# A change to a kernel

A Trainium2 kernel in Tile. Each change is traced through the code before it is run; then its result is given, and at the end why.

## The inputs

From the reference program:

~~~python
D_MODEL = 1024
BATCH = 1
SEQ = 256
DEPTH = 1
HEAD_DIM = 64
DILATED_GROUPS = ((128, 1), (512, 4), (2048, 16))
N_DIL = len(DILATED_GROUPS)
HEADS_PER_GROUP = 8
N_ATTN_HEADS = N_DIL * HEADS_PER_GROUP
ATTN_WIDTH = N_ATTN_HEADS * HEAD_DIM
ATTN_OUT_WIDTH = HEADS_PER_GROUP * HEAD_DIM
ATTN_BLOCK = 128
N_REL_BUCKETS = 32
REL_MAX_DISTANCE = 2048
D_INNER = 2 * D_MODEL
SSM_HEAD_DIM = 64
N_SSM_HEADS = D_INNER // SSM_HEAD_DIM
N_SSM_GROUPS = 4
HEADS_PER_SSM_GROUP = N_SSM_HEADS // N_SSM_GROUPS
D_STATE = 128
CONV_WIDTH = 4
SSD_CHUNK = 128
XBC_WIDTH = D_INNER + 2 * N_SSM_GROUPS * D_STATE
N_BRANCHES = 2
D_FF = -(-8 * D_MODEL // (3 * 256)) * 256
IN_PROJ_WIDTH = 3 * ATTN_WIDTH + D_INNER + XBC_WIDTH + N_SSM_HEADS + N_BRANCHES * D_MODEL
EPS = 1e-6
DEPTH_2 = 4
GRID_W = 64
CTX_LEN = 256
N_MIXERS = 3
D_FF_2 = 4 * D_MODEL
GLA_HEADS = 4
GLA_KEY_DIM = D_MODEL // 2
GLA_VAL_DIM = D_MODEL
GLA_DK = GLA_KEY_DIM // GLA_HEADS
GLA_DV = GLA_VAL_DIM // GLA_HEADS
def setup_inputs(seed=0):
    out = dict(first_inputs(seed))
    for name, value in second_inputs(seed + 1).items():
        if name != "x":
            out[name + "_2"] = value
    return out
def setup_inputs(seed=0):
    import zlib
    import numpy as np
    out = dict(_drawn_inputs(seed))
    spreads = {}
    factors = {'norm1_w': 2.782,
     'conv_b': 3.427,
     'ssm_norm_w': 4.72,
     'norm2_w': 3.795,
     'g_norm_mix_2': 5.091,
     'g_norm_mlp_2': 3.401,
     'gla_b_g_2': 4.261,
     'gla_g_head_2': 8.0,
     'conv_b_pw1_2': 43.289,
     'conv_b_dw_2': 37.326,
     'conv_ln_g_2': 43.538,
     'conv_ln_b_2': 178.795,
     'conv_b_pw2_2': 64.0,
     'attn_g_q_2': 28.379,
     'attn_g_k_2': 25.991,
     'd_skip': 2.9}
    for name, (base, spread) in spreads.items():
        noise = np.random.default_rng([zlib.crc32(name.encode()), seed]).standard_normal(out[name].shape)
        drawn = base * np.exp(spread * noise) if base else spread * noise
        out[name] = __import__('jax').numpy.asarray(drawn.astype(out[name].dtype))
    for name, factor in factors.items():
        out[name] = (out[name] * factor).astype(out[name].dtype)
    return out
~~~

## The kernel

This version passes the check below. Parts that the changes do not touch are left out, as marked.

~~~python
import math
from contextlib import ExitStack
import numpy as np
import concourse.bass as bass
import concourse.tile as tile
from concourse import mybir
from concourse._compat import with_exitstack
FT = mybir.dt.float32
FR = mybir.dt.float32r
BF = mybir.dt.bfloat16
AF = mybir.ActivationFunctionType
OP = mybir.AluOpType
AX = mybir.AxisListType
P = 128
D = 1024
KD8 = D // P
S = 256
N_HEADS = 24
N_DIL = 3
DILS = (1, 4, 16)
HPG = 8
HD = 64
WIN = 128
N_BUCKETS = 32
REL_MAX = 2048
NEG = -1.0e30
BW = 384
SSM_H = 32
SSM_G = 4
NST = 128
D_FF = 2816
NFF = D_FF // P
EPS = 1e-6
DEPTH2 = 4
DFF2 = 4 * D
GLA_H = 4
RANK = 16
CHUNK = 64
CW = 31
CPAD = CW // 2
NQ = 6
O_Q, O_K, O_V, O_Z, O_X, O_B, O_C, O_DT, O_G = (
    0, 1536, 3072, 4608, 6656, 8704, 9216, 9728, 9760)
def _ar(a, b):
    return np.arange(a, b)
def _weights():
    u = []
    def cut(name, key, idx, rows, cols, kt, cw, tm=False):
        u.append((name, key, idx, rows, cols, kt, cw, tm))
# ... lines 50 to 103 left out
def _plan():
    plan, off = {}, 0
    for name, _, _, _, _, kt, cw, _ in _weights():
        plan.setdefault(name, []).append((off, kt, cw))
        off += P * kt * cw
    return plan, off
VECS = [("one", 1), ("eps", 1), ("onesrow", 1),
# ... lines 111 to 118 left out
NVEC = _o
ROWS = [("gh0", 256), ("gh1", 256), ("gq", 64), ("gqs", 64), ("gk", 64), ("gks", 64), ("c", 2048)]
# ... lines 121 to 124 left out
NROW = _o
CSTS = [("ident", 128), ("ones", 128), ("tri", 128), ("cumf", 128), ("cumb", 128), ("maskf", 128), ("maskb", 64),
# ... lines 127 to 131 left out
NCST = _o
def _constants():
    c = np.zeros((P, NCST), np.float32)
    def put(n, a):
        o, w = COFF[n]
        c[:, o:o + w] = a
# ... lines 138 to 168 left out
def _bucket(dist):
    half = N_BUCKETS // 2
    d_f = np.maximum(dist, 1).astype(np.float32)
    large = half + (np.log(d_f / np.float32(half)) / np.float32(math.log(REL_MAX / half))
                    * np.float32(N_BUCKETS - half)).astype(np.int32)
    return np.where(dist < half, dist, np.minimum(large, N_BUCKETS - 1))
def _layout(inp):
# ... lines 176 to 201 left out
    def put(n, a, rows=P):
        o, w = VOFF[n]
        vec[:rows, o:o + w] = a
# ... lines 205 to 207 left out
    ones = np.zeros((P, 1), np.float32)
    ones[RANK] = ones[32 + RANK] = 1.0
    put("onesrow", ones)
    put("norm1", fm(inp["norm1_w"][0]))
    put("norm2", fm(inp["norm2_w"][0]))
# ... lines 213 to 245 left out
    cst, hot = _constants()
    tok = lambda a: np.ascontiguousarray(a.T.reshape(KD8, P, S).transpose(1, 0, 2))
    x = inp["x"][0]
    wm = inp["w_mod_2"].reshape(4, D, 48, P).transpose(0, 2, 3, 1)
    return {"x": tok(x), "ctx": tok(inp["ctx_2"][0]), "wpk": wpk, "wmod": np.ascontiguousarray(wm),
            "vec": np.concatenate([vec, quad.reshape(P, -1)], 1), "row": row, "cst": cst, "hot": hot, "g2": g2}
class Ps:
    def __init__(self, t):
        self.t = t
        self.begun = set()
    def start(self, lo=0, hi=128):
        want = range(lo // 32, (hi + 31) // 32)
        new = [q for q in want if q not in self.begun]
        self.begun.update(new)
        assert len(new) in (0, len(want))
        return bool(new)
DIR = 6
NU, SHIFT = 3, (2, 5)
SSD = 2, 6, 8, 8
PO3, MI3 = 'hf', 1
WARM = 16, 12, 16, 24, 16
INI = (0, 2), (0, 2), (0, 4), (0, 4), (0, 0), (0, 0), (0, 0), (0, 0)
LNB, SUMS, LNG = 1, {6: (0, 1, 2, 3, 4, 5)}, (0xaa, 0xff)
FK, FA, FPE = 'k', 1, True
CACT = (1, 1), (0, 0), (0, 0)
WRAW, WHI, MRAW = 3, 5, 3
PEN = 0, 1, 1
MR, MATT = (1, 4, 1), 0
LQ, LV, PR, TS = 2, 2, 8, (0, 1, 2, 3)
MBE = 4, 0, 2, 0
MB1, MMLP, MEV, MGLA = 2, 0, 1, (0, 0, 0, 0, 8, 0, 0)
TAPS = [(2, 0, 11, 1)] + [(2, 0, 11, 0)] * 4 + [(2, 0, 11, 1), (4, 0, 5, 1), (6, 0, 1, 1)]
NCT, NDG, NUU = 4, 1, 1
LN, TH = "natural_log_exp_and_others", "exp_and_others"
SETS = {AF.Ln: (LN,), AF.Exp: (LN, TH), AF.Tanh: (TH,)}
@with_exitstack
def tile_blocks(ctx: ExitStack, tc: tile.TileContext, x, cx, wpk, wmod, vecd, rowd, cstd, hotd, g2d, out,
                stages=("b1", "l0", "l1", "l2", "l3")):
    nc = tc.nc
    plan, _ = _plan()
    PSUM = bass.MemoryType.PSUM
    V, A, T, G = nc.vector, nc.scalar, nc.tensor, nc.gpsimd
    glob = ctx.enter_context(tc.tile_pool(name="glob", bufs=1))
    ps_p = ctx.enter_context(tc.tile_pool(name="psum", bufs=1, space=PSUM))
    dr = ctx.enter_context(tc.tile_pool(name="dr", bufs=1, space=bass.MemoryType.DRAM))
    class Pool:
        def __init__(self, name, w=512):
            self.w = w
            self.cm = tc.tile_pool(name=name, bufs=1, reuse_waits="tile")
        def __enter__(self):
            self.p = self.cm.__enter__()
            self.n = {}
            return self
        def __exit__(self, *a):
            return self.cm.__exit__(*a)
        def tags(self, **n):
            self.n.update(n)
            return self
        def __call__(self, tag, shape, dt=FT, pad=None):
            return self.p.tile(shape, dt, name=tag, tag=tag, bufs=self.n[tag], padded_shape=pad)
    def ct(pool, n=512, tag="ct"):
        return pool(tag, [P, n], pad=[P, pool.w if tag == "ct" else n])
    def PL():
        return Ps(ps_p.tile([P, 512], FT, name="pl", tag="pl", bufs=3))
    def PA():
        return Ps(ps_p.tile([P, 512], FT, name="pa", tag="pa", bufs=5))
    def S0(n):
        return glob.tile([P, n], FT, name="s0", tag="s0", bufs=16, padded_shape=[P, 16])
    cst = glob.tile([P, COFF["cos"][0]], FT, name="cst")
    vec = glob.tile([P, NVEC], FT, name="vec")
    X = glob.tile([P, KD8, 512], FT, name="X")
    MOD = glob.tile([P, DEPTH2, 48, 2], FT, name="MOD")
    cs = glob.tile([P, 2, D], FT, name="cs")
    def vv(n, i=0, w=1):
        o = VOFF[n][0] + i
        return vec[:, o:o + w]
    def cc(n):
        o, w = COFF[n]
        return cst[:, o:o + w]
    ident, ones = cc("ident"), cc("ones")
    tab = {"cur": None, "load": None, "since": []}
    def order(a, b):
        tc.add_manual_dep(a, b.name, mybir.DependencyInfo(mybir.DependencyClass.NoSync, mybir.DependencyReason.DATA),
                          reason="table set")
    def act(out, in_, f, **kw):
        if f in SETS:
            if tab["cur"] not in SETS[f]:
                ld = A.preload_act_table_set(SETS[f][0]).ins
                for i in tab["since"]:
                    order(ld, i)
                tab.update(cur=SETS[f][0], load=ld, since=[])
            i = A.activation(out, in_, f, **kw).ins
            order(i, tab["load"])
            tab["since"].append(i)
        else:
            A.activation(out, in_, f, **kw)
    zero = glob.tile([P, P], BF, name="zero")
    V.memset(zero, 0.0)
    def warm(n, after=None):
        b = PA().t.rearrange("p (r i) -> p r i", r=4)
        for i in range(n):
            m = T.matmul(b, zero, zero[:, None, :].to_broadcast([P, 4, P]), start=True, stop=True).ins
            if after is not None:
                order(m, after)
    last_unit = [None]
    class Unit:
        def __init__(self, name, i, after=()):
            off, self.kt, self.cw = plan[name][i]
            n = self.kt * self.cw
            self.parts = []
            last_unit[0] = self
            for h in range(n // 1024):
                raw = glob.tile([P, 1024], FT, name="wraw", tag="wraw", bufs=WRAW)
                self.dma = nc.sync.dma_start(raw, bass.AP(tensor=wpk.tensor, offset=wpk.offset + off + h * 1024, ap=[[n, P], [1, 1024]])).ins
                hi = glob.tile([P, 1024], FR, name="whi", tag="whi", bufs=WHI)
                lo = glob.tile([P, 1024], FR, name="wlo", tag="wlo", bufs=WHI)
                i = A.copy(hi, raw).ins, V.tensor_tensor(lo, raw, hi, op=OP.subtract).ins
                for a, b in zip(i, after[h] if after and isinstance(after[0], tuple) else after):
                    if b is not None:
                        order(a, b)
                self.parts.append((hi, lo))
        def cols(self, o, n):
            hi, lo = self.parts[o // 1024]
            return hi[:, o % 1024:o % 1024 + n], lo[:, o % 1024:o % 1024 + n]
        def at(self, k, f):
            return self.cols((f * self.kt + k) * P, P)
        def row(self, k):
            return self.cols(k * self.cw, self.cw)
    def mm3(ps, o, a, b, stop):
        for i, (l, r) in enumerate(((a[0], b[0]), (a[0], b[1]), (a[1], b[0]))):
            T.matmul(o, l, r, start=ps.start(), stop=stop and i == 2)
    def split(src, hi, lo):
        A.copy(hi, src)
        return V.tensor_tensor(lo, src, hi, op=OP.subtract).ins
    class Acts:
        def __init__(self, n, tag):
            self.n, self.per, self.t, self.tag = n, 512 // n, {}, tag
        def at(self, k, c0=0, n=None):
            i = k // self.per
            if i not in self.t:
                self.t[i] = [glob.tile([P, self.per, self.n], FR, name=self.tag, tag=self.tag, bufs=16, padded_shape=[P, 512 // self.n, self.n])
                             for _ in range(2)]
            hi, lo = self.t[i]
            n = self.n if n is None else n
            return hi[:, k % self.per, c0:c0 + n], lo[:, k % self.per, c0:c0 + n]
    def H2():
        return glob.tile([P, 2, 256], FT, name="hA", tag="hA", bufs=16)
    def O2(shape, dt=FT):
        return glob.tile(shape, dt, name="oA", tag="oA", bufs=16)
    norm_end, hold = [], []
    def rstd_of(pool, ps, n, N, tag="ct"):
        y, vh, t, r = (ct(pool, N, tag) for _ in range(4))
        act(y, ps, AF.Ln, bias=vv("eps"), scale=1.0 / n)
        V.tensor_scalar(vh, ps, -0.5 / n, -0.5 * EPS, op0=OP.mult, op1=OP.add)
        act(y, y, AF.Exp, scale=-0.5)
        sq = A.activation(t, y, AF.Square).ins
        tab["since"].append(sq)
        V.tensor_tensor(t, t, vh, op=OP.mult)
        norm_end[:] = sq, V.scalar_tensor_tensor(r, t, 1.5, y, op0=OP.add, op1=OP.mult).ins
        return r
    def rstd_small(ss, n, w):
        y, vh, t, r = S0(w), S0(w), S0(w), S0(w)
        act(y, ss, AF.Ln, bias=vv("eps"), scale=1.0 / n)
        act(y, y, AF.Exp, scale=-0.5)
        V.tensor_scalar(vh, ss, -0.5 / n, -0.5 * EPS, op0=OP.mult, op1=OP.add)
        V.tensor_tensor(t, y, y, op=OP.mult)
        V.tensor_tensor(t, t, vh, op=OP.mult)
        V.scalar_tensor_tensor(r, t, 1.5, y, op0=OP.add, op1=OP.mult)
        return r
    def sumsq(pool, get, nk, N, pe=False, tag="ct", gain=None):
        acc = None
        ps = PA()
        for k in range(nk):
            q = ct(pool, N, tag)
            act(q, get(k), AF.Square, **({"scale": vv(gain, k)} if gain else {}))
            if pe:
                T.matmul(ps.t[:, :N], ones, q, start=k == 0, stop=k == nk - 1)
            elif k == nk - 1:
                if acc is not None:
                    T.matmul(ps.t[:, :N], ones, acc, start=True, stop=False)
                T.matmul(ps.t[:, :N], ones, q, start=acc is None, stop=True)
            elif acc is None:
                acc = q
            else:
                V.tensor_tensor(acc, acc, q, op=OP.add)
        return ps.t[:, :N]
    def norm_plain(pool, get, g, N, pe=False):
        r = rstd_of(pool, sumsq(pool, get, KD8, N, pe), D, N)
        warm(WARM[2])
        h = Acts(N, "hA")
        for k in range(KD8):
            f = ct(pool, N)
            V.scalar_tensor_tensor(f, get(k), vv(g, k), r, op0=OP.mult, op1=OP.mult)
            last = split(f, *h.at(k))
        hold[:] = [last]
        return h
    mod_state = {"i": 0, "after": None, "pool": None}
    mod_layers = [l for l in range(DEPTH2) if f"l{l}" in stages]
    def mod_step():
# ... lines 445 to 447 left out
        ld = nc.sync.dma_start(raw, wmod[l, f]).ins
        if mod_state["after"] is not None and i < MR[0]:
            order(ld, mod_state["after"])
        for s in range(2):
            m = V.scalar_tensor_tensor(pool("mj", [P, D], BF), raw, 0.5, cs[:, s], op0=OP.mult, op1=OP.mult,
# ... lines 453 to 460 left out
    def mod_steps(l, n):
        while n and l in mod_layers and mod_state["i"] < 48 * mod_layers.index(l) + 48:
            mod_step()
            n -= 1
    def mod_until(l, q):
        while mod_state["i"] < 48 * mod_layers.index(l) + q // 2 * 16 + 16:
            mod_step()
    def mod_in(pool, n):
        mod_state["pool"] = pool.tags(mr=n, mj=1)
    def residual(ps, k, gate, N):
        for s in range(N // 256):
            c = slice(s * 256, s * 256 + 256)
            V.scalar_tensor_tensor(X[:, k, c], ps[:, c], gate(k, s), X[:, k, c], op0=OP.mult, op1=OP.add)
    def fm2(name, i, a, outer="f", after=()):
        w = Unit(name, i, after)
        ps = PL()
        order_ = [(k, f) for k in range(w.kt) for f in range(2)]
        if outer == "f":
            order_.sort(key=lambda x: x[1])
        for k, f in order_:
            mm3(ps, ps.t[:, f * 256:f * 256 + 256], w.at(k, f), a.at(k), k == w.kt - 1 and f == 1)
        return ps.t.rearrange("p (f t) -> p f t", f=2)
    def head_bias(pool):
        ud = dr.tile([24, P, BW], FT, name="ud")
        wide = []
        for g in range(N_DIL):
# ... lines 487 to 493 left out
            rows = dr.tile([HPG, BW], FT, name=f"rows{g}")
            nc.scalar.dma_start(rows, u)
            wide.append((ud[g * HPG:(g + 1) * HPG], rows))
        def spread(after):
            for dst, rows in wide:
                i = nc.scalar.dma_start(dst, rows[:, None, :].to_broadcast([HPG, P, BW])).ins
                order(i, after)
        return ud, spread
    def decays(pool, h):
        w = Unit("dt", 0)
        ps = PL()
        for k in range(KD8):
            mm3(ps, ps.t[:, :256], w.at(k, 0), h.at(k), k == KD8 - 1)
        xd = glob.tile([32, 256], FT, name="xd")
        act(xd, ps.t[0:32, :256], AF.Identity, bias=vec[0:32, VOFF["dt_bias"][0]:VOFF["dt_bias"][0] + 1])
        tmv = glob.tile([P, 128], FT, name="tmv")
        lad = dr.tile([32, 256], FT, name="lad")
        return (lambda p: decay_sums(p, xd, lad, tmv), lad,
                tmv[:, 0:64].rearrange("p (c h) -> p c h", c=2), tmv[:, 64:128].rearrange("p (c h) -> p c h", c=2))
# ... lines 513 to 516 left out
        V.tensor_scalar(den, e, 2.0, None, op0=OP.add)
        V.reciprocal(den, den)
        V.tensor_tensor(z, e, den, op=OP.mult)
        V.tensor_tensor(z2, z, z, op=OP.mult)
# ... lines 521 to 524 left out
        V.tensor_tensor(pol, pol, z, op=OP.mult)
        V.scalar_tensor_tensor(e, xd, 0.0, pol, op0=OP.max, op1=OP.add)
# ... lines 527 to 533 left out
        ps = PA()
# ... lines 535 to 538 left out
    def attention(pool, h, ud, spread, ab, late):
# ... lines 540 to 550 left out
        def proj(name, dst, i):
            ps = fm2(name, i, h)
            t = O2([P, 2, 256]) if name == "q" else pool(name, [P, 2, 256])
            A.copy(t, ps)
            dst.append(t)
# ... lines 556 to 563 left out
        def load_bias(hh):
            bt = bts[hh] = pool("bt", [P, 3, 256])
            row = ud[hh]
            nc.gpsimd.dma_start(bt, bass.AP(tensor=row.tensor, offset=row.offset + 128, ap=[[BW - 1, P], [HPG * P * BW, 3], [1, 256]]))
        def logits(hh, qb):
# ... lines 569 to 574 left out
            L = pool("L1", [P, 768]) if qb else pool("L0", [P, 384])
# ... lines 576 to 586 left out
        def soft(L):
            nm, dn = S0(1), S0(1)
            V.tensor_reduce(nm, L, axis=AX.X, op=OP.max, negate=True)
            act(L, L, AF.Exp, bias=nm, accum_out=dn)
            V.reciprocal(dn, dn)
            V.tensor_scalar(L, L, dn, None, op0=OP.mult)
        def values(hh, qb, L):
# ... lines 594 to 598 left out
            PT = pool("P1", [P, 768]) if qb else pool("P0", [P, 384])
# ... lines 600 to 617 left out
        for n, (hh, qb) in enumerate(its):
# ... lines 619 to 624 left out
            L = logits(hh, qb)
# ... lines 626 to 631 left out
    def ssd(pool, h, lad, dt_tm, la_tm, ys):
        pool.tags(la=SSD[0], m=SSD[1], ct=SSD[2], c1=SSD[3], raw=2)
        c1 = lambda: ct(pool, 256, "c1")
        cw = glob.tile([P, 120], FT, name="cw")
# ... lines 636 to 650 left out
        for g in range(SSM_G):
# ... lines 652 to 690 left out
            pt = PA()
            T.matmul(pt.t, btm[:, 0, :], xde, start=True, stop=True)
            st = ct(pool)
            A.copy(st, pt.t)
            yg = [pool("ct", [P, 2, 256]) for _ in range(2)]
            for i in range(2):
# ... lines 697 to 699 left out
                M = []
                for c in range(2):
# ... lines 702 to 706 left out
                    V.tensor_tensor(m, m, btm[:, 1 + c, None, :].to_broadcast([P, 4, P]), op=OP.mult)
                    M.append(m)
                py = PA()
                for f in range(2):
                    for a in range(2):
                        j = f * 2 + a
                        x_ = slice((i * 4 + j) * HD, (i * 4 + j + 1) * HD)
                        o = py.t[a * 64:a * 64 + 64, f * 256:f * 256 + 256]
                        T.matmul(o[:, 0:P], xdt[0][:, x_], M[0][:, j, :], start=py.start(a * 64, a * 64 + 64), stop=False)
                        T.matmul(o[:, P:256], xdt[1][:, x_], M[1][:, j, :], start=False, stop=False)
                        T.matmul(o[:, P:256], st[:, x_], Ce[:, j, :], start=False, stop=f == 1)
                for f in range(2):
                    V.scalar_tensor_tensor(yg[i][:, f, :], xs[i][:, f, :], vv("d_skip", g * 4 + i * 2 + f),
                                           py.t[:, f * 256:f * 256 + 256], op0=OP.mult, op1=OP.add)
                V.scalar_tensor_tensor(yg[i], yg[i], 0.5, zt[i], op0=OP.mult, op1=OP.mult)
            rs = rstd_of(pool, sumsq(pool, lambda k: yg[k // 2][:, k % 2, :], 4, 256, tag="c1"), 512, 256, "c1")
            for f in range(4):
                t = c1()
                V.scalar_tensor_tensor(t, yg[f // 2][:, f % 2, :], vv("ssm_norm", g * 4 + f), rs, op0=OP.mult, op1=OP.mult)
                split(t, *ys.at(g * 4 + f))
    def open_nt():
        nt[0] = ctx.enter_context(Pool("nt", 256)).tags(ct=8)
    def block1(early, final):
        with Pool("b1a") as pool:
            pool.tags(ct=10, hot=3, u=3)
            h = norm_plain(pool, lambda k: X[:, k, 0:256], "norm1", 256)
            ud, spread = head_bias(pool)
            late, lad, dt_tm, la_tm = decays(pool, h)
        ab = Acts(256, "oA")
        with Pool("b1b") as pool:
            attention(pool, h, ud, spread, ab, late)
        with Pool("b1c") as pool:
            mg = [X[:, 2 * i:2 * i + 2, 256:512] for i in range(4)]
            w = None
            for i in range(4):
# ... lines 742 to 749 left out
                V.scalar_tensor_tensor(mg[i], mg[i], 1.0, pb.t.rearrange("p (f t) -> p f t", f=2), op0=OP.add, op1=OP.mult)
            ys = Acts(256, "oA")
            ssd(pool, h, lad, dt_tm, la_tm, ys)
        with Pool("b1e") as pool:
            pool.tags(ct=4)
            mod_in(pool, MBE[0])
            sgs = []
            for i in range(4):
                ps = fm2("g1", i, h)
                sg = pool("ct", [P, 2, 256])
                act(sg, ps, AF.Tanh, scale=0.5)
                sgs.append(sg)
                mod_steps(0, MBE[1])
            mh = Acts(256, "hA")
            for i in range(4):
                sg = sgs[i]
# ... lines 766 to 785 left out
        with Pool("b1d", 256) as pool:
# ... lines 787 to 791 left out
            def ffo(i, a):
                w = Unit("fo", i)
                for f in range(8):
                    b = acc[f // 2]
                    for k in range(2):
                        mm3(b, b.t[:, (f % 2) * 256:(f % 2) * 256 + 256], w.at(k, f), a.at(k),
                            i == NFF // 2 - 1 and k == 1 and f % 2 == 1)
            for i in range(NFF // 2):
                a = Acts(256, "oA")
                for j in range(2):
                    ps = fm2("fi", 2 * i + j, h, "f" if i or j else FK, norm_end if FA and j and not i else ())
                    sg = ct(pool, 256)
                    act(sg, ps[:, 0, :], AF.Tanh, scale=0.5)
                    V.scalar_tensor_tensor(sg, sg, 1.0, ps[:, 0, :], op0=OP.add, op1=OP.mult)
                    V.scalar_tensor_tensor(sg, ps[:, 1, :], 0.5, sg, op0=OP.mult, op1=OP.mult)
                    split(sg, *a.at(j))
                if prev is not None:
                    ffo(i - 1, prev)
                    mod_steps(0, MB1)
# ... lines 811 to 813 left out
            for i in range(4):
                V.tensor_tensor(X[:, 2 * i:2 * i + 2, 0:256], acc[i].t.rearrange("p (f t) -> p f t", f=2),
                                X[:, 2 * i:2 * i + 2, 0:256], op=OP.add)
            s1 = sumsq(pool, lat, KD8, 256)
            s2 = sumsq(pool, lat, KD8, 256, True, gain="final")
            final(rstd_of(nt[0], s1, D, 256), s2)
    def norm_stats(pool, gm, s, pre, pe):
        c = slice(s * 256, s * 256 + 256)
        get = lambda k: X[:, k, c]
        if not pre:
            return rstd_of(pool, sumsq(pool, get, KD8, 256, pe), D, 256), lambda k: gm[:, 2 * k + s:2 * k + s + 1]
        gain, rs, s2 = pre
        t, r = ct(pool, 256), ct(pool, 256)
        act(t, rs, AF.Square)
        V.tensor_tensor(t, s2, t, op=OP.mult)
        r2 = rstd_of(pool, t, D, 256)
        V.tensor_tensor(r, r2, rs, op=OP.mult)
        gg = S0(8)
        o = VOFF[gain][0]
        V.tensor_tensor(gg, gm.rearrange("p (k s) -> p k s", s=2)[:, :, s], vec[:, o:o + 8], op=OP.mult)
        return r, lambda k: gg[:, k:k + 1]
    def norm_mod(pool, l, part, stats, s, h, pre=None):
        c = slice(s * 256, s * 256 + 256)
        r, g = stats
        for k in range(KD8):
            f = ct(pool, 256)
            hi, lo = h.at(k, s * 256, 256)
            sh = MOD[:, l, part * 24 + k, s:s + 1]
            V.scalar_tensor_tensor(f, X[:, k, c], g(k), r, op0=OP.mult, op1=OP.mult)
            act(hi, f, AF.Identity, bias=sh)
            V.scalar_tensor_tensor(lo, f, sh, hi, op0=OP.add, op1=OP.subtract)
        for k in range(KD8 if pre else 0):
            V.scalar_tensor_tensor(X[:, k, c], X[:, k, c], vv(pre[0], k), pre[1], op0=OP.mult, op1=OP.mult)
    class Norm:
        def __init__(self, l, part, N):
            self.l, self.part, self.h, self.gm = l, part, Acts(N, "hA"), None
        def stats(self, s, pool, pre=None):
            if self.gm is None:
                self.gm = S0(16)
                o = VOFF["g_mlp" if self.part else "g_mix"][0] + self.l * 8
                V.scalar_tensor_tensor(self.gm.rearrange("p (k s) -> p k s", s=2), MOD[:, self.l, self.part * 24 + 8:self.part * 24 + 16, :], 1.0,
                                       vec[:, o:o + 8, None].to_broadcast([P, 8, 2]), op0=OP.add, op1=OP.mult)
            st = norm_stats(pool, self.gm, s, pre, PEN[s if self.h.n == 512 else 2])
            if self.h.n == 256:
                warm(WARM[1])
            return lambda: norm_mod(pool, self.l, self.part, st, s, self.h, pre)
        def __call__(self, s, pool=None):
            self.stats(s, pool or nt[0])()
    nt = [None]
    def lin(name, i, h, N, bank=PL, after=()):
        w = Unit(name, i, after)
        for f in range(2):
            ps = bank()
            n = N[f] if isinstance(N, tuple) else N
            for k in range(w.kt):
                mm3(ps, ps.t[:, :n], w.at(k, f), h.at(k, 0, n), k == w.kt - 1)
            yield f, ps.t[:, :n]
    def stag(ws, h, s, outer, fs=(0, 1), bank=PL):
        ps = [bank() for _ in ws]
        order_ = [(k, i, j) for k in range(ws[0].kt) for i in range(len(ws)) for j in range(len(fs))]
        if outer == "f":
            order_.sort(key=lambda x: x[1:])
        elif outer == "h":
            order_.sort(key=lambda x: (x[0] > 5, *x[1:]))
        for k, i, j in order_:
            w, b = ws[i], ps[i]
            mm3(b, b.t[:, j * 256:j * 256 + 256], w.at(k, fs[j]), h.at(k, s * 256, 256), k == w.kt - 1 and j == len(fs) - 1)
        return [b.t for b in ps]
    def res1(ps, k, g, l, s):
        c = slice(s * 256, s * 256 + 256)
        V.scalar_tensor_tensor(X[:, k, c], ps, MOD[:, l, g + k, s:s + 1], X[:, k, c], op0=OP.mult, op1=OP.add)
    def project_out(l, name, h, N, hook, stagger=False):
        mod_until(l, 4)
        if stagger:
            ws = [Unit(name, i, stagger[2 * i:2 * i + 2]) for i in (0, 1)]
            for s in range(2):
                for i, ps in enumerate(stag(ws, h, s, "kf"[s])):
                    for f in range(2):
                        res1(ps[:, f * 256:f * 256 + 256], 2 * i + f, 16, l, s)
        for i in range(0 if stagger or N == 256 else 2):
            for f, ps in lin(name, i, h, N):
                for s in range(2):
                    res1(ps[:, s * 256:s * 256 + 256], 2 * i + f, 16, l, s)
        if N == 512:
            ws = [Unit(name, i, stagger[2 * i:2 * i + 2] if stagger else ()) for i in (2, 3)]
            for s in range(2):
                for i, ps in enumerate(stag(ws, h, s, "f")):
                    for f in range(2):
                        res1(ps[:, f * 256:f * 256 + 256], 4 + 2 * i + f, 16, l, s)
                hook(s)
        else:
            for p in range(2):
                ws = [Unit(name, 2 * p + i) for i in range(2)]
                for i, ps in enumerate(stag(ws, h, 0, PO3[p])):
                    for f in range(2):
                        res1(ps[:, f * 256:f * 256 + 256], 4 * p + 2 * i + f, 16, l, 0)
            hook(0)
    def mlp(l, N, h, hook):
        with Pool(f"mlp{l}") as pool:
            mod_in(pool, MR[1])
            mlp_in(l, N, h, hook, pool.tags(ct=8))
    def mlp_in(l, N, h, hook, pool):
        def square(ps, n):
            r, m = ct(pool, n), ct(pool, n)
            act(r, ps, AF.Relu)
            V.scalar_tensor_tensor(m, ps, 0.0, r, op0=OP.max, op1=OP.mult)
            return m
        def into(s):
            a = Acts(N, "oA")
            if s == 0 and N == 512:
                ws = [Unit(f"l{l}mi", i) for i in range(2)]
                for t in range(2):
                    for i, ps in enumerate(stag(ws, h, t, "kf"[t])):
                        m = square(ps, 512)
                        for f in range(2):
                            split(m[:, f * 256:f * 256 + 256], *a.at(2 * i + f, t * 256, 256))
                return a
            for i in range(2):
                for f, ps in lin(f"l{l}mi", 2 * s + i, h, N, after=norm_end[:] if MI3 and i and not s else ()):
                    split(square(ps, N), *a.at(2 * i + f))
            return a
        def outof(s, a):
            if s == 7 and N == 512:
                ws = [Unit(f"l{l}mo", 2 * s + c) for c in range(2)]
                for t in range(2):
                    for c in range(2):
                        for f2 in range(2):
                            ps, = stag(ws[c:c + 1], a, t, "f", (2 * f2, 2 * f2 + 1), PA)
                            for f in range(2):
                                res1(ps[:, f * 256:f * 256 + 256], c * 4 + f2 * 2 + f, 40, l, t)
                    hook(t)
                return
            for c in range(2):
                w = Unit(f"l{l}mo", 2 * s + c)
                for f in range(4):
                    ps = PA()
                    for k in range(4):
                        mm3(ps, ps.t[:, :N], w.at(k, f), a.at(k), k == 3)
                    if s >= MMLP and (c * 4 + f) % MEV == 0:
                        mod_steps(l + 1, 1)
                    for t in range(N // 256):
                        res1(ps.t[:, t * 256:t * 256 + 256], c * 4 + f, 40, l, t)
                if s == 7:
                    nc.sync.dma_start(out[:, c * 4:c * 4 + 4], X[:, c * 4:c * 4 + 4, 0:out.shape[2]])
        prev = None
        for s in range(8):
            a = into(s)
            if prev is not None:
                outof(s - 1, prev)
            prev = a
        hook(None)
        outof(7, prev)
    def gla(l, last, h, streams, hook, pending):
        with Pool(f"gla{l}") as pool:
            mod_in(pool, MR[2])
            gla_in(l, last, h, streams, hook, pending, pool.tags(q=2, k=2, v=3, sr=3, ct=8, st=5, gh=1))
    def gla_in(l, last, h, streams, hook, pending, pool):
        j = l // 3
        mods = lambda i: mod_steps(l, MGLA[i])
        NO = 256 if last else 512
        nt_ = NO // P
        gh = pool("gh", [P, 256])
        nc.sync.dma_start(gh, bass.AP(tensor=rowd.tensor, offset=rowd.offset + ROFF[f"gh{j}"][0], ap=[[0, P], [1, 256]]))
        V.tensor_scalar(gh, gh, 0.5, None, op0=OP.mult)
# ... lines 978 to 980 left out
        def qk_put(q, kk, f, ps, c):
            if f == 0:
                A.activation(q[:, c], ps, AF.Copy, scale=128.0 ** -0.5)
            else:
                A.copy(kk[:, c], ps)
        def qk(hd):
            q, kk = pool("q", [P, NO], pad=[P, 512]), pool("k", [P, 512])
            for f, ps in lin(f"l{l}qk", hd, h, (NO, 512)):
                qk_put(q, kk, f, ps, slice(0, ps.shape[1]))
            return q, kk
        def tokens(w, t2):
            ps = PL()
            for t in range(2):
                for k in range(KD8):
                    mm3(ps, ps.t[:, t * 256:t * 256 + 256], h.at(k, (t2 + t) * P, P), w.row(k), k == KD8 - 1 and t == 1)
            return ps.t
        def put_v(p):
            v = pool("v", [P, 2, 256])
            A.copy(v.rearrange("p t e -> p (t e)"), p)
            return v
        def put_r(p):
            o = pool("sr", [P, 2, 256])
            o2 = o.rearrange("p t e -> p (t e)")
            act(o2, p, AF.Tanh, scale=0.5)
            V.scalar_tensor_tensor(o2, o2, 1.0, p, op0=OP.add, op1=OP.mult)
            V.tensor_tensor(o, o, gh[:, None, :].to_broadcast([P, 2, 256]), op=OP.mult)
            return o
# ... lines 1008 to 1010 left out
        for s in streams:
            c = slice(s * 256, s * 256 + 256)
            fs = (1,) if last and s else (0, 1)
            ps, = stag([wq], h, s, "k" if s == streams[0] else "f", fs)
            for i, f in enumerate(fs):
                qk_put(*nxt, f, ps[:, i * 256:i * 256 + 256], c)
            ps = PL()
            for k in range(KD8):
                mm3(ps, ps.t[:, 0:256], wg.at(k, 0), h.at(k, s * 256, 256), k == KD8 - 1)
            act(h1[:, c], ps.t[0:64, 0:256], AF.Identity, bias=vec[0:64, VOFF["onesrow"][0]:VOFF["onesrow"][0] + 1])
# ... lines 1021 to 1024 left out
        for hd in range(GLA_H):
            for d in range(2):
# ... lines 1027 to 1031 left out
                m = gates[hd, d] = glob.tile([P, 512], FT, name="oA", tag="oA", bufs=16)
# ... lines 1033 to 1049 left out
    def gla_head(l, hd, nt_, pool, q, kk, v, sr, gates, om, next_qk, mods):
# ... lines 1051 to 1054 left out
        mid, last = [], []
# ... lines 1056 to 1109 left out
        def add(t, l_, r_):
            todo[t] -= 1
            o = 1 - t % 2
            T.matmul(at(t), l_, r_, start=pos[t // 2].start(), stop=todo[t] == 0 and todo[t - t % 2 + o] == 0)
# ... lines 1114 to 1153 left out
        return nxt
    def conformer(l, h, hook):
        with Pool(f"conv{l}") as pool:
            conformer_in(l, h, hook, pool.tags(ct=NCT, u=NU, acc=8, hw=1, dg=NDG, wq=1, half=1, U=NUU, D4=1))
    def conformer_in(l, h, hook, pool):
        N = 512
# ... lines 1160 to 1164 left out
        UW = 512 + 3 * CPAD
# ... lines 1166 to 1174 left out
        acc, last7 = [], []
        at = lambda k: acc[k]
        def glu(i, pa, pg, dst, ns):
            n = ns * 256
            sg, av = ct(pool, n), ct(pool, n)
            act(sg, pg, AF.Tanh, bias=bg[:, i:i + 1], scale=0.5)
            act(av, pa, AF.Identity, bias=vv("b_pw1", i))
            V.scalar_tensor_tensor(dst, sg.rearrange("p (s t) -> p s t", s=ns), 1.0,
                                   av.rearrange("p (s t) -> p s t", s=ns), op0=OP.add, op1=OP.mult)
# ... lines 1184 to 1187 left out
        def taps(i):
# ... lines 1189 to 1192 left out
            if nq:
                L = 256 + CPAD + 256 + 4 * (nq - 1)
                U = pool("U", [P, 4, L], pad=[P, 4, 512 + CPAD + 4 * (NQ - 1)])
# ... lines 1196 to 1231 left out
        pd, p2, part, summed = [], [], [], []
        def shift():
            pm_ = PA().t
            for k in range(SHIFT[0]):
                T.matmul(pm_, ones, at(k), start=k == 0, stop=k == SHIFT[0] - 1)
            A.activation(sh, pm_, AF.Copy, scale=-1.0 / (SHIFT[0] * P))
# ... lines 1238 to 1287 left out
        ds, rs, ends = [], [], []
        def stats(s):
            d, q = ct(nt[0], 256), ct(nt[0], 256)
            A.activation(d, pd[0][:, cs_[s]], AF.Copy, scale=1.0 / D)
            act(q, d, AF.Square)
            V.scalar_tensor_tensor(q, p2[0][:, cs_[s]], 1.0 / D, q, op0=OP.mult, op1=OP.subtract)
            rs.append(rstd_of(pool, q, 1, 256))
            ends.extend(norm_end)
            ds.append(d)
# ... lines 1297 to 1312 left out
        at_ = None, *last7, *ends
        project_out(l, f"l{l}p2", u2, N, hook, [tuple(at_[j] for j in x) for x in INI])
    def gqa(l, h, hook):
        N = 512
        with Pool(f"gqa{l}") as pool:
            pool.tags(k=4, v=2, rope=1, g4=1, cs=1)
            qf = [[O2([P, 512], FR) for _ in range(2)] for _ in range(8)]
            kf = [[pool("k", [P, 512], FR) for _ in range(2)] for _ in range(2)]
            vt = [pool("v", [P, 2, 256]) for _ in range(2)]
            with Pool(f"gqp{l}") as p2:
                gqa_project(l, h, pool, p2.tags(ct=7), qf, kf, vt)
            om = Acts(N, "oA")
            with Pool(f"gqs{l}") as p2:
                gqa_attend(p2.tags(pr=PR, PT=4), qf, kf, vt, om)
            project_out(l, f"l{l}o", om, N, hook)
    def gqa_project(l, h, pool, p2, qf, kf, vt):
        rope = pool("rope", [P, 2, 2, 128])
# ... lines 1330 to 1339 left out
        def heads(src, i, s):
            hh = lambda: p2("ct", [P, 2, 4, 64])
            f3 = lambda a: a.rearrange("p t h e -> p (t h) e")
            s3 = src.rearrange("p (h e) -> p h e", h=8)
            sq, xn = hh(), hh()
            act(f3(sq), s3, AF.Square)
            ss = S0(8)
            V.tensor_reduce(ss, f3(sq), axis=AX.X, op=OP.add)
            rs = rstd_small(ss, 64, 8)
            V.tensor_tensor(f3(xn), s3, rs[:, :, None].to_broadcast([P, 8, 64]), op=OP.mult)
            if s == 0:
                o, y = hh(), hh()
                C, R = (rope[:, i, c, :].rearrange("p (t e) -> p t e", t=2)[:, :, None, :] for c in range(2))
                V.tensor_tensor(o, xn, C.to_broadcast([P, 2, 4, 64]), op=OP.mult)
                V.tensor_tensor(y[:, :, :, 0:32], xn[:, :, :, 32:64], R[:, :, :, 0:32].to_broadcast([P, 2, 4, 32]), op=OP.mult)
                V.tensor_tensor(y[:, :, :, 32:64], xn[:, :, :, 0:32], R[:, :, :, 32:64].to_broadcast([P, 2, 4, 32]), op=OP.mult)
                V.tensor_tensor(o, o, y, op=OP.add)
                return o
            V.tensor_tensor(f3(xn), f3(xn), g4[:, i * 128:i * 128 + 64][:, None, :].to_broadcast([P, 8, 64]), op=OP.mult)
            return xn
        def part(w, c, s):
            ps = PL()
            for t in range(2):
                for k in range(KD8):
                    mm3(ps, ps.t[:, t * 256:t * 256 + 256], h.at(k, (2 * s + t) * P, P), w.row(k), k == KD8 - 1 and t == 1)
            if c == 5:
                A.copy(vt[s].rearrange("p t e -> p (t e)"), ps.t)
                return
            return heads(ps.t, c // 4, s).rearrange("p t h e -> p t (h e)")
        def turn(o, c, s):
            pt = PA()
            for f in range(2):
                for t in range(2):
                    T.transpose(pt.t[:, f * 256 + t * P:f * 256 + t * P + P], o[:, t, f * P:f * P + P], ident)
            for f in range(2):
                dst = kf[f] if c == 4 else qf[c * 2 + f]
                split(pt.t[:, f * 256:f * 256 + 256], *(d[:, s * 256:s * 256 + 256] for d in dst))
        ws = {c: Unit(f"l{l}qkv", c) for c in (4, 5)}
        todo = []
        for c, s in [(4, 0), (5, 0), (4, 1), (5, 1)] + [(c, s) for c in range(4) for s in range(2)]:
            if c not in ws:
                ws[c] = Unit(f"l{l}qkv", c)
            o = part(ws[c], c, s)
            if len(todo) == 2:
                turn(*todo.pop(0))
            if o is not None:
                todo.append((o, c, s))
        warm(WARM[4])
        for x_ in todo:
            turn(*x_)
    def gqa_attend(pool, qf, kf, vt, om):
        PTs, pos = {}, {}
        def logits(ft, t):
            nk, k0 = (512, 0) if t < 2 else (256, 256)
            ps = [PA() for _ in range(2)]
            q = [[x[a * 64:a * 64 + 64, t * P:t * P + P] for x in qf[ft]] for a in range(2)]
            k = [[x[a * 64:a * 64 + 64, k0:k0 + nk] for x in kf[ft // 4]] for a in range(2)]
            for i, (l, r) in enumerate(((0, 0), (0, 1), (1, 0))):
                for a in range(2):
                    T.matmul(ps[a].t[:, :nk], q[a][l], k[a][r], start=i == 0, stop=i == 2)
            return [b.t[:, :nk] for b in ps]
        def soft(pss):
            nm, dn = S0(2), S0(2)
            out = []
            for a, ps in enumerate(pss):
                V.tensor_reduce(nm[:, a:a + 1], ps, axis=AX.X, op=OP.max, negate=True)
                pr = pool("pr", [P, ps.shape[1]], pad=[P, 512])
                act(pr, ps, AF.Exp, bias=nm[:, a:a + 1], accum_out=dn[:, a:a + 1])
                out.append(pr)
            V.reciprocal(dn, dn)
            for a, pr in enumerate(out):
                G.tensor_scalar(pr, pr, dn[:, a:a + 1], None, op0=OP.mult)
            return out
        def values(ft, t, prs):
            nk = prs[0].shape[1]
            for a, pr in enumerate(prs):
# ... lines 1416 to 1419 left out
                PT = PTs[ft, a] if t < 2 else PTs[ft, a][1]
# ... lines 1421 to 1425 left out
        def final(ft):
            po = PA()
            for c, nb in ((0, 4), (1, 2)):
                for b in range(nb):
                    for a in range(2):
                        r0 = a * 64
                        vc = (2 * (ft // 4) + a) * 64
                        kb = b if c == 0 else 2 + b
                        T.matmul(po.t[r0:r0 + 64, c * 256:c * 256 + 256], vt[kb // 2][:, kb % 2, vc:vc + 64], PTs[ft, a][c][:, b, :],
                                 start=po.start(r0, r0 + 64), stop=c == 1 and b == nb - 1)
            split(po.t, *om.at(ft))
        its = [(ft, t) for ft in range(8) for t in TS]
        lq = [logits(*it) for it in its[:LQ]]
        prev = []
        def rest():
            it = prev.pop(0)
            values(*it)
            if it[1] == TS[-1]:
                final(it[0])
# ... lines 1445 to 1455 left out
    if "b1" in stages:
        for k in range(0, KD8, 2):
            (nc.scalar if k % 4 else nc.sync).dma_start(X[:, k:k + 2, 0:256], x[:, k:k + 2])
    else:
# ... lines 1460 to 1462 left out
    def conditions(th_):
        o = ROFF["c"][0]
        nc.scalar.dma_start(cs.rearrange("p s d -> p (s d)"), bass.AP(tensor=rowd.tensor, offset=rowd.offset + o, ap=[[0, P], [1, 2 * D]]))
        for s in range(2):
            for i in range(2):
                c, th = cs[:, s, i * 512:i * 512 + 512], th_()
                act(th, c, AF.Tanh, scale=0.5)
                V.scalar_tensor_tensor(c, th, 1.0, c, op0=OP.add, op1=OP.mult)
    layers = [l for l in range(DEPTH2) if f"l{l}" in stages]
    nxt = Norm(layers[0], 0, 512) if layers else None
    def early(pool):
        if nxt:
            mod_until(layers[0], 1)
            nxt(1, pool)
    pending = []
    def final(rs, s2):
        if nxt:
            pending.append(nxt.stats(0, nt[0], ("final", rs, s2)))
        else:
            for k in range(KD8):
                V.scalar_tensor_tensor(X[:, k, 0:256], X[:, k, 0:256], vv("final", k), rs, op0=OP.mult, op1=OP.mult)
    if "b1" in stages:
        block1(early, final)
    else:
        conditions(lambda: O2([P, 512]))
        nc.scalar.dma_start(X[:, :, 256:512], cx)
        open_nt()
    if layers:
        if "b1" not in stages:
            with Pool("mods") as pool:
                mod_in(pool, 4)
                mod_until(layers[0], 5)
            nxt(1)
            nxt(0)
    for i, l in enumerate(layers):
        last = l == DEPTH2 - 1
        mid = Norm(l, 1, 256 if last else 512)
        if l % 3 == 0:
            gla(l, last, nxt.h, (1, 0) if i == 0 else (0, 1), mid, pending)
        elif l % 3 == 1:
            conformer(l, nxt.h, mid)
        else:
            gqa(l, nxt.h, mid)
        if i + 1 < len(layers):
            after = Norm(layers[i + 1], 0, 512)
            def hook(s, l2=layers[i + 1], n=after):
                if s is None:
                    mod_until(l2, 1)
                else:
                    n(s)
        else:
            after, hook = None, lambda s: None
        mlp(l, 256 if last else 512, mid.h, hook)
        nxt = after
    if f"l{DEPTH2 - 1}" not in stages:
        nc.sync.dma_start(out, X[:, :, 0:out.shape[2]])
_ORDER = ["x", "ctx", "wpk", "wmod", "vec", "row", "cst", "hot", "g2"]
def kernel(**inputs):
    import concourse.bacc as _bacc
    import concourse.tile as _tile
    from concourse.bass_utils import run_bass_kernel_spmd as _run
    lay = _layout({k: np.asarray(v) for k, v in inputs.items()})
    nc = _bacc.Bacc("TRN2", target_bir_lowering=False, num_devices=1)
    arrays, args = {}, []
    for n in _ORDER:
        a = np.ascontiguousarray(lay[n])
        arrays[f"in_{n}_dram"] = a
        args.append(nc.dram_tensor(f"in_{n}_dram", a.shape, mybir.dt.from_np(a.dtype), kind="ExternalInput").ap())
    args.append(nc.dram_tensor("out_0_dram", (P, KD8, S), FT, kind="ExternalOutput").ap())
# ... lines 1532 to 1537 left out
~~~

## The check

Each version is built for the chip and then run in the instruction-level simulator with its race detector on. The run must end, and the outputs must be finite and agree with the reference within bounds. A version can fail by a data race, a semaphore race, a deadlock, NaN or inf, wrong values, a read of memory that it has not written, or a refusal by the build. The simulator fills memory that was never written with NaN and refuses most reads of bytes that still belong to an earlier tile. Tile gives a tile its slot at its first write; tiles of one tag take their slots in the order in which the code first writes them, while other ready work may be reordered; a deadlock over slots is found when the kernel is built. The race detector takes semaphore waits and drains, with what follows from them, as order. Queue order serves between TensorE's matmuls and transposes, except in the row-tile case below; on another engine it does not order a compute instruction's write after an earlier compute instruction's read, whatever the distance. It also counts as data races, when nothing orders them, two engines on one PSUM bank and 32-partition quadrant, reads included; two matmuls from different row tiles of one tiling mode into one bank and quadrant; and two Pool instructions in which different Q7 cores both read or both write the same 16 partitions, the cores being counted from each operand's start partition. A wait on an engine's compute instruction covers its earlier compute instructions. Most reads of SBUF or PSUM bytes last written under another tensor's name are refused, padding included.

## Change 1, to the kernel above

~~~diff
--- before.py
+++ after.py
@@ -260,6 +260,7 @@
         assert len(new) in (0, len(want))
         return bool(new)
 DIR = 6
+LATE = 7
 NU, SHIFT = 3, (2, 5)
 SSD = 2, 6, 8, 8
 PO3, MI3 = 'hf', 1
@@ -393,8 +394,10 @@
     def O2(shape, dt=FT):
         return glob.tile(shape, dt, name="oA", tag="oA", bufs=16)
     norm_end, hold = [], []
-    def rstd_of(pool, ps, n, N, tag="ct"):
-        y, vh, t, r = (ct(pool, N, tag) for _ in range(4))
+    def rstd_of(pool, ps, n, N, tag="ct", r=None):
+        y, vh, t = (ct(pool, N, tag) for _ in range(3))
+        if r is None:
+            r = ct(pool, N, tag)
         act(y, ps, AF.Ln, bias=vv("eps"), scale=1.0 / n)
         V.tensor_scalar(vh, ps, -0.5 / n, -0.5 * EPS, op0=OP.mult, op1=OP.add)
         act(y, y, AF.Exp, scale=-0.5)
@@ -429,6 +432,10 @@
             else:
                 V.tensor_tensor(acc, acc, q, op=OP.add)
         return ps.t[:, :N]
+    late = []
+    def run_late():
+        while late:
+            late.pop(0)()
     def norm_plain(pool, get, g, N, pe=False):
         r = rstd_of(pool, sumsq(pool, get, KD8, N, pe), D, N)
         warm(WARM[2])
@@ -725,7 +732,7 @@
                 V.scalar_tensor_tensor(t, yg[f // 2][:, f % 2, :], vv("ssm_norm", g * 4 + f), rs, op0=OP.mult, op1=OP.mult)
                 split(t, *ys.at(g * 4 + f))
     def open_nt():
-        nt[0] = ctx.enter_context(Pool("nt", 256)).tags(ct=8)
+        nt[0] = ctx.enter_context(Pool("nt", 256)).tags(ct=6, sq=2)
     def block1(early, final):
         with Pool("b1a") as pool:
             pool.tags(ct=10, hot=3, u=3)
@@ -846,13 +853,32 @@
             V.scalar_tensor_tensor(X[:, k, c], X[:, k, c], vv(pre[0], k), pre[1], op0=OP.mult, op1=OP.mult)
     class Norm:
         def __init__(self, l, part, N):
-            self.l, self.part, self.h, self.gm = l, part, Acts(N, "hA"), None
-        def stats(self, s, pool, pre=None):
+            self.l, self.part, self.h, self.gm, self.acc = l, part, Acts(N, "hA"), None, {}
+        def gains(self):
             if self.gm is None:
                 self.gm = S0(16)
                 o = VOFF["g_mlp" if self.part else "g_mix"][0] + self.l * 8
                 V.scalar_tensor_tensor(self.gm.rearrange("p (k s) -> p k s", s=2), MOD[:, self.l, self.part * 24 + 8:self.part * 24 + 16, :], 1.0,
                                        vec[:, o:o + 8, None].to_broadcast([P, 8, 2]), op0=OP.add, op1=OP.mult)
+        def square(self, k, s):
+            x_ = X[:, k, s * 256:s * 256 + 256]
+            if s not in self.acc:
+                self.acc[s] = ct(nt[0], 256, "sq")
+                act(self.acc[s], x_, AF.Square)
+                return
+            q = ct(nt[0], 256)
+            act(q, x_, AF.Square)
+            V.tensor_tensor(self.acc[s], self.acc[s], q, op=OP.add)
+        def put_off(self, s):
+            self.gains()
+            def rest():
+                ps = PA().t[:, :256]
+                T.matmul(ps, ones, self.acc[s], start=True, stop=True)
+                r = rstd_of(nt[0], ps, D, 256, r=self.acc[s])
+                norm_mod(nt[0], self.l, self.part, (r, lambda k: self.gm[:, 2 * k + s:2 * k + s + 1]), s, self.h)
+            late.append(rest)
+        def stats(self, s, pool, pre=None):
+            self.gains()
             st = norm_stats(pool, self.gm, s, pre, PEN[s if self.h.n == 512 else 2])
             if self.h.n == 256:
                 warm(WARM[1])
@@ -875,13 +901,17 @@
             order_.sort(key=lambda x: x[1:])
         elif outer == "h":
             order_.sort(key=lambda x: (x[0] > 5, *x[1:]))
-        for k, i, j in order_:
+        for n, (k, i, j) in enumerate(order_):
+            if n == LATE:
+                run_late()
             w, b = ws[i], ps[i]
             mm3(b, b.t[:, j * 256:j * 256 + 256], w.at(k, fs[j]), h.at(k, s * 256, 256), k == w.kt - 1 and j == len(fs) - 1)
         return [b.t for b in ps]
-    def res1(ps, k, g, l, s):
+    def res1(ps, k, g, l, s, norm=None):
         c = slice(s * 256, s * 256 + 256)
         V.scalar_tensor_tensor(X[:, k, c], ps, MOD[:, l, g + k, s:s + 1], X[:, k, c], op0=OP.mult, op1=OP.add)
+        if norm is not None:
+            norm.square(k, s)
     def project_out(l, name, h, N, hook, stagger=False):
         mod_until(l, 4)
         if stagger:
@@ -889,18 +919,18 @@
             for s in range(2):
                 for i, ps in enumerate(stag(ws, h, s, "kf"[s])):
                     for f in range(2):
-                        res1(ps[:, f * 256:f * 256 + 256], 2 * i + f, 16, l, s)
+                        res1(ps[:, f * 256:f * 256 + 256], 2 * i + f, 16, l, s, hook)
         for i in range(0 if stagger or N == 256 else 2):
             for f, ps in lin(name, i, h, N):
                 for s in range(2):
-                    res1(ps[:, s * 256:s * 256 + 256], 2 * i + f, 16, l, s)
+                    res1(ps[:, s * 256:s * 256 + 256], 2 * i + f, 16, l, s, hook)
         if N == 512:
             ws = [Unit(name, i, stagger[2 * i:2 * i + 2] if stagger else ()) for i in (2, 3)]
             for s in range(2):
                 for i, ps in enumerate(stag(ws, h, s, "f")):
                     for f in range(2):
-                        res1(ps[:, f * 256:f * 256 + 256], 4 + 2 * i + f, 16, l, s)
-                hook(s)
+                        res1(ps[:, f * 256:f * 256 + 256], 4 + 2 * i + f, 16, l, s, hook)
+                hook.put_off(s)
         else:
             for p in range(2):
                 ws = [Unit(name, 2 * p + i) for i in range(2)]
@@ -940,8 +970,8 @@
                         for f2 in range(2):
                             ps, = stag(ws[c:c + 1], a, t, "f", (2 * f2, 2 * f2 + 1), PA)
                             for f in range(2):
-                                res1(ps[:, f * 256:f * 256 + 256], c * 4 + f2 * 2 + f, 40, l, t)
-                    hook(t)
+                                res1(ps[:, f * 256:f * 256 + 256], c * 4 + f2 * 2 + f, 40, l, t, hook)
+                    hook.put_off(t)
                 return
             for c in range(2):
                 w = Unit(f"l{l}mo", 2 * s + c)
@@ -961,7 +991,8 @@
             if prev is not None:
                 outof(s - 1, prev)
             prev = a
-        hook(None)
+        if hook is not None:
+            mod_until(hook.l, 1)
         outof(7, prev)
     def gla(l, last, h, streams, hook, pending):
         with Pool(f"gla{l}") as pool:
@@ -1361,6 +1392,8 @@
             ps = PL()
             for t in range(2):
                 for k in range(KD8):
+                    if t * KD8 + k == LATE:
+                        run_late()
                     mm3(ps, ps.t[:, t * 256:t * 256 + 256], h.at(k, (2 * s + t) * P, P), w.row(k), k == KD8 - 1 and t == 1)
             if c == 5:
                 A.copy(vt[s].rearrange("p t e -> p (t e)"), ps.t)
@@ -1505,14 +1538,9 @@
             gqa(l, nxt.h, mid)
         if i + 1 < len(layers):
             after = Norm(layers[i + 1], 0, 512)
-            def hook(s, l2=layers[i + 1], n=after):
-                if s is None:
-                    mod_until(l2, 1)
-                else:
-                    n(s)
         else:
-            after, hook = None, lambda s: None
-        mlp(l, 256 if last else 512, mid.h, hook)
+            after = None
+        mlp(l, 256 if last else 512, mid.h, after)
         nxt = after
     if f"l{DEPTH2 - 1}" not in stages:
         nc.sync.dma_start(out, X[:, :, 0:out.shape[2]])
~~~

### Trace

1. Hunks in order.
 - `LATE = 7`, a constant.
 - `rstd_of` may take its result tile from the caller.
 - `late` list and `run_late()`.
 - `open_nt`: tag `ct` 8 to 6, new tag `sq` 2, all [P, 256] fp32.
 - `Norm`: `acc` dict, `gains`, `square` (SBUF `sq`, `ct`), `put_off` (one `pa` bank, `ct`, `hA`).
 - `stag`: `run_late()` at trip 7. `res1`: optional `norm.square`.
 - `project_out`: passes `hook` to `res1`, uses `hook.put_off(s)` for N=512.
 - `outof(7)`: the same. `mlp_in`: `mod_until(hook.l, 1)`.
 - `part` of gqa: `run_late()` at t*8+k == 7.
 - The driver passes `after` (a Norm or None) in place of the closure.

2. Names. `block1` assigns `late` from `decays`; that is local to `block1`, and `attention` takes its own parameter. `put_off` and `run_late` see the list in `tile_blocks`. `put_off(s)` binds `s` as an argument, so the lambda over `self.gm` indexes the right stream. No collision in the printed lines.

3. Tag `ct` of `nt` with 6 slots: can `sumsq` still run when `acc` is the first `q` and seven more follow? A ring would stall on the seventh tile. The passing code settles how slots are handed out: at ct=8, `sumsq` takes 0 to 7, `rstd_of` 8 to 11, and the eight `f` tiles of `norm_mod` are 12 to 19. In a ring, tile 19 would need the slot of `r` (11), which the same instruction reads. That code builds, so any released slot serves. With 6 slots, acc plus one or two `q` fit. For l=3's `mid`, `PEN[2]` is 1, and each `q` goes after its matmul.

4. Conformer `stats`. After s=0, `d0` stays live in `nt`; `r0` lies in the conformer's own `pool`, which `rstd_of` is given. For s=1: `d1`, `q1` make 1+2 = 3. `vh` reads `q1` last, so `q1` is then released: `d0 d1` = 2. In the conformer's `pool`, with `NCT` = 4, the multiply by `vh` frees `vh`, then `r1` takes its slot: `r0 y t r1` = 4. Exactly full in that `pool`, no cycle. Afterwards two are held in `nt` and four are free. Lines 1297 to 1312, which consume `ds` and `rs`, are left out; nothing printed shows a further `nt` tile there.

5. The `final` path. `rs` is held; `t`, `y`, `vh` make 4; then `t'`, `r2` and `r`, which gets its slot at its own first write. At the handover `rs` and `r` are held, leaving 4 slots for the `f` tiles of `norm_mod`. The place where `pending` is popped in `gla_in` is left out; the `gla_in` lines printed before it make no other `nt` tile. Closed as far as printed.

6. Tag `sq`, 2 slots. In `project_out`, `acc[0]` and `acc[1]` take both. `rest` writes `r` into `acc[s]` after the matmul reads it, and Tile orders that reuse by its dependency tracking. `norm_mod` is the last reader. The next Norm's first `square` comes in `outof(7)`; by then both mid `rest` calls have run: s=0 in `stag` for s=1 of `project_out`, s=1 in the first `stag` of `into(0)`. So both slots are released by earlier instructions.

7. Are all eight squares taken after the final X? In `project_out` with `stagger`, `2*i+f` gives 0 to 3 per stream, then `4+2*i+f` gives 4 to 7. Without it, `lin` gives 0 to 3 for both streams, then 4 to 7. In `outof(7)`, `c*4+f2*2+f` runs 0 to 7 within each t. Each square follows its own residual, and only s=7 passes the hook. The sum is complete at `put_off`.

8. Is the shift and scale ready? `gains` reads MOD of the new layer; `mod_until(hook.l, 1)` precedes `outof(7)` and gives 16 entries: shift 0 to 7 and scale 8 to 15. For the middle norm `mod_until(l, 4)` fills 48. Ready.

9. Does `run_late` fire in every `stag`? Lengths: 2 units x 8 k x 2 f = 32 in mlp; in `outof(7)` 4 x 1 x 2 = 8, so n reaches 7 exactly; gla with one unit 16, and with `fs=(1,)` 8. All exceed 7.

10. Is `h` of stream 1 written before it is read?
 - `into(0)`: t=0 reads columns 0:256, written in s=1's `stag`; trip 7 writes 256:512; t=1 reads them after. Later slices use `lin` over 512 columns, after that.
 - l=2 gqa: `part(4,0)` reads columns 0:128 for k=0 to 6, then the late call, then k=7. Stream 1 is first read by `(4,1)`.
 - l=3 gla: streams (0,1), `stag([wq], h, 0, ...)` comes first, 16 trips. Lines 1008 to 1010 before it are left out.
 - l=1 conformer: its input projection is left out. `glu` takes `ns`, the number of streams, which fits a per-stream start. `lin` does not call `run_late`, so this point rests on unseen lines; no printed line shows a stream-1 read first.

11. The l=3 path. `mid = Norm(3, 1, 256)`; the N=256 branch still calls `hook(0)`, which `__call__` serves, and its `res1` calls pass no norm. `after` is None: `mlp_in` tests it, and `outof` at N=256 never touches `hook`. No call on None.

12. PSUM. `rest` takes one of five `pa` banks. In `outof(7)` t=1 it sits beside one half-filled accumulation; its `start=True` clears bits only in its own 2 KiB bank, as the Trainium skill's PSUM page describes. The open bank keeps its `Ps` state, so trip 7 adds. The conformer's held `pd` and `p2` are consumed before its `project_out`.

13. Tag `hA`. A [P,1,512] tile for 8 k and hi/lo makes 16 tiles. `after.h` is first written in `outof(7)`, after `into(7)`, the last reader of `mid.h`. The second half is written later into the same tiles under the same name. `gm` holds one of 16 `s0` slots; gqa's small tiles start only after its late call.

14. Operands and tables. `square` is a ScalarE Square, SBUF to SBUF, followed by a VectorE add starting on partition 0; the matmul is fp32 with `ones`, as in `sumsq`. Ln and Exp inside `rest` go through `act`, so the table ordering follows trace order. Changed `norm_end` values reach weight splits only for N=256 (`MI3`), where the norm is immediate, and conformer `ends`, copied at once. Nothing points forward.

15. Weighing. No fault appears in the printed lines. The riskiest new access is the delayed stream-1 write of `h`, closed by the `LATE` calls in `stag` and `part` ahead of the stream-1 reads; the conformer's hidden start is the residual doubt, followed by the six slots. The forecast is a pass.

Verdict before the run: it passes the check (chance of passing: 82 in 100).

### Result

The version passed the check. It also gave the right result on a Trainium2 chip.

## Why change 1 passed

A near version read memory that it had not written, or went out of bounds:

~~~text
RuntimeError: Attempt to read data for sbuf tensor hA_13678 (id: 2044) accessed memory that's potentially conflicting with
  - hA_10506 (line 387, id: 1506)
~~~

From that version to this one:

~~~diff
--- before.py
+++ after.py
@@ -261,5 +261,5 @@
         return bool(new)
 DIR = 6
-LATE = 8
+LATE = 7
 NU, SHIFT = 3, (2, 5)
 SSD = 2, 6, 8, 8
~~~

The tightest place is the last MLP slice. In `outof(7)` each `stag` call has one unit, four k and two f: 8 trips, n = 0 to 7. `hook.put_off(0)` follows t=0, and only `if n == LATE: run_late()` in the first `stag` of t=1 can write stream 0 of the next layer's `h` there. With `LATE = 7` it fires on the last trip. Stream 1 then waits for the next layer, which must read only stream 0 before its own late call; the conformer's opening lines are left out. In gqa, `part` runs it at t=0, k=7, before `(4, 1)`.

With `LATE = 8` no trip of `outof(7)` matches. Both closures stay queued, so the next layer starts with neither stream of its `h` written. In the printed gqa code, all eight t=0 reads would precede the call at t=1, k=0. `h.at` makes a tile on first use, so such a read meets bytes that no one wrote under that name. The message says this: a read for `hA_13678` hits bytes of `hA_10506`. It does not name the layer; likely it is the conformer, the first layer after an MLP, whose opening lines are left out. The deciding rule, no read of bytes last written under another tensor's name, comes from the check and the message; the trip count comes from the code.

The trace in hindsight. The forecast was right. Step 9 decided it: 4 x 1 x 2 = 8 trips, so "n reaches 7 exactly"; step 10 added the order of stream reads. Recounted: 8, 16 and 32 trips, 16 `hA` tiles, 16 and 48 modulation entries. The trace did not say what a value of 8 would do: it named stream 1 as the riskiest, while the near version loses stream 0.

Steps 4, 5 and 10 rested partly on left-out lines. The pass settles that the six `ct` slots build and that the conformer's hidden start reads no unwritten `h` in this version. The chip result was also right.

To carry over. When a producer is deferred to a fixed trip of a later loop, count the trips of the shortest loop meant to run it, and check that the first reader of each deferred part comes after that trip.
